# A change to a kernel

A Trainium2 kernel in Tile. Each change is traced through the code before it is run; then its result is given, and at the end why.

## The inputs

From the reference program:

~~~python
D_MODEL = 1024
BATCH = 1
SEQ = 512
DEPTH = 1
GRID_W = 64
CTX_LEN = 256
N_MOD = 6
EPS = 1e-6
NEG_INF = -1e30
D_MIX = D_MODEL
NA_HEAD_DIM = 64
D_NA = D_MIX // 2
NA_HEADS = D_NA // NA_HEAD_DIM
NA_WIN_H = 8
NA_WIN_W = 16
RPB_H = 2 * NA_WIN_H - 1
RPB_W = 2 * NA_WIN_W - 1
D_HY = D_MIX // 4
HY_ORDER = 2
HY_SHORT = 3
HY_EMB = 33
HY_FILT = 64
HY_FAST_DECAY = 0.3
HY_SLOW_DECAY = 1.5
HY_TARGET = 1e-2
D_CF = D_MIX - D_NA - D_HY
CF_KERNEL = 31
D_IN = 3 * D_NA + (HY_ORDER + 1) * D_HY + 2 * D_CF
N_EXPERTS = 16
EC_CAPACITY = 2
EXPERT_FF = 2 * D_MODEL
kernel_name = 'hybrid_na_hyena_conformer_ecmoe_dit'
~~~

The reference program's inputs, by name, type and shape:

~~~text
x: float32 [1, 512, 1024]
c: float32 [1, 1024]
ctx: float32 [1, 256, 1024]
c_ctx: float32 [1024]
w_mod: float32 [1, 1024, 6144]
b_mod: float32 [1, 6144]
norm1_g: float32 [1, 1024]
norm2_g: float32 [1, 1024]
w_in: float32 [1, 1024, 2816]
na_rpb: float32 [1, 8, 15, 31]
hy_short_w: float32 [1, 3, 768]
hy_short_b: float32 [1, 768]
hy_filt_w1: float32 [1, 33, 64]
hy_filt_b1: float32 [1, 64]
hy_filt_freq: float32 [1, 64]
hy_filt_w2: float32 [1, 64, 64]
hy_filt_b2: float32 [1, 64]
hy_filt_w3: float32 [1, 64, 1024]
hy_bias_d: float32 [1, 2, 256]
cf_dw_w: float32 [1, 31, 256]
cf_dw_b: float32 [1, 256]
cf_ln_g: float32 [1, 256]
cf_ln_b: float32 [1, 256]
w_out: float32 [1, 1024, 1024]
router_w: float32 [1, 1024, 16]
expert_w1: float32 [1, 16, 1024, 2048]
expert_w3: float32 [1, 16, 1024, 2048]
expert_w2: float32 [1, 16, 2048, 1024]
final_norm_g: float32 [1024]
~~~

## The kernel

This version passes the check below. Parts that the changes do not touch are left out, as marked.

~~~python
import math
from collections import deque
from contextlib import ExitStack
import concourse.bass as bass
import concourse.tile as tile
from concourse import mybir
from concourse._compat import with_exitstack
FT = mybir.dt.float32
FR = mybir.dt.float32r
I32 = mybir.dt.int32
U32 = mybir.dt.uint32
AF = mybir.ActivationFunctionType
OP = mybir.AluOpType
AX = mybir.AxisListType
PSUM = bass.MemoryType.PSUM
DRAM = bass.MemoryType.DRAM
D = 1024
S = 512
NCTX = 256
E = 16
CAP = 64
FF = 2048
EPS = 1e-6
NU = 21
RPBW = 63
P1 = {}
# ... lines 27 to 29 left out
    P1[_name] = slice(_n, _n + _w)
    _n += _w
P1N = _n
C1 = {}
_n = 0
for _name, _w in (("id", 128), ("e0", 128), ("e32", 128), ("e2", 128), ("sel", 384), ("mask", 96)):
    C1[_name] = slice(_n, _n + _w)
    _n += _w
C1N = _n
KB = [0, 8, 24, 32]
TYPE = [0, 1, 1, 2]
OFF = [15, 7, -1]
@with_exitstack
def hybrid_kernel(ctx: ExitStack, tc: tile.TileContext, a, out: bass.AP):
    nc = tc.nc
    ctx.enter_context(tc.manual_schedule())
    small = ctx.enter_context(tc.tile_pool(name="small", bufs=1))
    big = ctx.enter_context(tc.tile_pool(name="big", bufs=NU))
    work = ctx.enter_context(tc.tile_pool(name="work", bufs=6))
    psum = ctx.enter_context(tc.tile_pool(name="psum", bufs=2, space=PSUM))
    dram = ctx.enter_context(tc.tile_pool(name="dram", bufs=1, space=DRAM))
    used = [0]
    ready = {}
    limit = [6]
    trace = []
    def U(name, dt=FT):
        used[0] += 1
        trace.append((name, used[0], len(ready)))
        assert used[0] <= NU, (name, trace[-60:])
        return big.tile([128, 2048], dt, name=name, tag="U")
    loads = deque()
    def pump(keep=0):
        while loads and used[0] < NU - keep and len(ready) < limit[0]:
            loads.popleft()()
    def free(k=1, keep=0):
        used[0] -= k
        pump(keep)
    def free_only(k=1):
        used[0] -= k
    def psA(name="psA"):
        return psum.tile([128, 512], FT, name=name, tag="A", bufs=4)
    def psT(name="psT"):
        return psum.tile([128, 512], FT, name=name, tag="T", bufs=2)
    def psY(name="psY"):
        return psum.tile([128, 512], FT, name=name, tag="Y", bufs=2)
    def W(name="w", dt=FT):
        return work.tile([128, 514], dt, name=name, tag="w")[:, 0:512]
    mm = nc.tensor.matmul
    alt = [0]
    def copy(out_, in_):
        alt[0] ^= 1
        if alt[0]:
            nc.scalar.activation(out_, in_, AF.Copy)
        else:
            nc.vector.tensor_copy(out_, in_)
    p1 = small.tile([128, P1N], FT, name="p1")
    nc.scalar.dma_start(p1, a["p1"])
    c1 = small.tile([128, C1N], FT, name="c1")
    nc.scalar.dma_start(c1, a["c1"])
    ident = c1[:, C1["id"]]
    bmod = small.tile([32, 512], FT, name="bmod", tag="s2")
    nc.scalar.dma_start(bmod, a["bmod"])
    eps = small.tile([128, 1], FT, name="eps")
    nc.vector.memset(eps, EPS)
    ones = small.tile([128, 128], FT, name="ones")
    nc.vector.memset(ones, 1.0 / 256.0)
    iota = small.tile([128, 512], FT, name="iota")
    nc.gpsimd.iota(iota.rearrange("p (c r) -> p c r", r=8), pattern=[[1, 64], [64, 8]], base=0,
                   channel_multiplier=0, allow_small_or_imprecise_dtypes=True)
    g1bc = small.tile([128, D], FT, name="g1bc")
    g2h = small.tile([128, 512], FT, name="g2h")
    A1 = small.tile([128, 2, 8], FT, name="A1")
    B1 = small.tile([128, 2, 8], FT, name="B1")
    A2 = small.tile([128, 8], FT, name="A2")
    B2 = small.tile([128, 8], FT, name="B2")
    def small_t(name, n, dt=FT, bufs=4):
        return work.tile([128, n], dt, name=name, tag=name, bufs=bufs)
    def rsqrt_mean(dst, ss, n):
        v = small_t("rv", n)
        t = small_t("rt", n)
        y = small_t("ry", n, I32)
        nc.vector.tensor_scalar(v, ss, 1.0 / D, EPS, op0=OP.mult, op1=OP.add)
        nc.vector.tensor_scalar(y, v.bitcast(I32), -0.5, 1597463007.0, op0=OP.mult, op1=OP.add)
        yf = y.bitcast(FT)
        for i in range(3):
            nc.vector.tensor_mul(t, yf, yf)
            nc.vector.tensor_mul(t, t, v)
            nc.vector.tensor_scalar(t, t, -0.5, 1.5, op0=OP.mult, op1=OP.add)
            nc.vector.tensor_mul(dst if i == 2 else yf, yf, t)
    x = a["x"].rearrange("(r c) d -> c r d", r=8)
    o_rows = out.rearrange("(r c) d -> c r d", r=8)
    def load(key, src, view=lambda t: t):
        def go():
            t = U("ld")
            nc.sync.dma_start(view(t), src)
            ready[key] = t
        loads.append(go)
    def take(key):
        while key not in ready:
            assert loads and used[0] < NU, key
            loads.popleft()()
        return ready.pop(key)
    def load_x(tag, i):
        def go():
            t = U("ld")
            for h in range(2):
                b = 2 * i + h
                nc.sync.dma_start(t[:, h * D:(h + 1) * D], x[16 * b:16 * b + 16])
            ready[tag, i] = t
        loads.append(go)
    v512 = lambda t: t.rearrange("p (k n) -> p k n", n=512)
    load_x("x", 0)
    load_x("x", 1)
    def load_dz():
        t = U("ld")
        nc.sync.dma_start(t[:, :1024].rearrange("p (j n) -> p j n", n=256),
                          a["decay"].rearrange("(j p) n -> p j n", p=128))
        nc.sync.dma_start(t[0:33, 1024:1536], a["zt"])
        nc.sync.dma_start(t[0:1, 1536:2048], a["drow"])
        ready["dz"] = t
    loads.append(load_dz)
    def load_w3():
        t = U("ld")
        nc.sync.dma_start(t[0:64, :1024], a["fw3"])
        ready["fw3"] = t
    loads.append(load_w3)
    load("dc", a["dftc"].rearrange("(j p) f -> p j f", p=128), v512)
    load("ds", a["dfts"].rearrange("(j p) f -> p j f", p=128), v512)
    def load_wm(g, k):
        load(("wm", g, k), a["w_mod"][k * 128:(k + 1) * 128, g * 2048:(g + 1) * 2048])
    def load_win(c, u):
        n, c0 = CH[c]
        w_in = a["w_in"][:, c0:c0 + n]
        kk = 2048 // n
        load(("win", c, u), w_in[u * kk * 128:(u + 1) * kk * 128].rearrange("(k p) n -> p k n", p=128),
             lambda t: t.rearrange("p (k n) -> p k n", n=n))
    CH = {"cf": (512, 2304), "hy0": (512, 1536), "hy1": (256, 2048), "q": (512, 0), "k": (512, 512), "v": (512, 1024)}
# ... lines 167 to 170 left out
    for k in range(8):
        load_wm(1, k)
        if k == 5:
            load_win("hy0", 0)
    for k in range(8):
        load_wm(2, k)
        if k == 2:
            load_win("hy0", 1)
        if k == 6:
            load_win("hy1", 0)
    load("wf", a["wf"].rearrange("(j p) m f -> p j (m f)", p=128), lambda t: t.rearrange("p (j n) -> p j n", n=1024))
    load("wi", a["wi"].rearrange("(j p) m t -> p j (m t)", p=128), v512)
    load_win("q", 0)
    load_win("q", 1)
# ... lines 185 to 190 left out
    def load_g(i):
        def go():
            t = U("ld")
            for h in range(4):
                src = bass.AP(tensor=rp.tensor, offset=rp.offset + (4 * i + h) * 15 * RPBW,
                              ap=[[1, 16], [RPBW, 8], [1, 7 * RPBW + 48]])
                nc.gpsimd.dma_start(t[:, h * 512:h * 512 + 7 * RPBW + 48], src)
            ready["g", i] = t
        loads.append(go)
# ... lines 200 to 206 left out
    for e in range(E):
        for k in range(8):
            load(("w1", e, k), a["w1"][e, k * 128:(k + 1) * 128, :])
            load(("w3", e, k), a["w3"][e, k * 128:(k + 1) * 128, :])
        for j in range(8):
            load(("w2", e, j), a["w2"][e, j * 256:(j + 1) * 256].rearrange("(k p) n -> p k n", p=128),
                 lambda t: t.rearrange("p (k n) -> p k n", n=1024))
    def norm_rows(src, n, dst, ss, name):
        for i in range(n):
            nc.scalar.activation(dst[i], src[i], AF.Square, accum_out=ss[:, i:i + 1])
        rs = small.tile([128, n], FT, name=name)
        rsqrt_mean(rs, ss[:, :n], n)
        for i in range(n):
            nc.vector.tensor_scalar(dst[i], src[i], rs[:, i:i + 1], None, op0=OP.mult)
    xa = [take(("x", 0)), take(("x", 1))]
    ss = small.tile([128, 4], FT, name="ssx")
    xn = [U("xn0"), U("xn1")]
    pump(8)
    half = lambda t, i: t[:, i * D:(i + 1) * D]
    norm_rows([half(xa[b // 2], b % 2) for b in range(4)], 4, [half(xn[b // 2], b % 2) for b in range(4)], ss, "rsx")
    free_only(2)
    hr = [U("hr0"), U("hr1")]
    def transpose_rows(src, n, dst, ncol):
        for i in range(n):
            for k4 in range(2):
                p = psT("pT")
                for k in range(4):
                    nc.tensor.transpose(p[:, k * 128:(k + 1) * 128],
                                        src[i][:, (4 * k4 + k) * 128:(4 * k4 + k + 1) * 128], ident)
                copy(dst(k4)[:, :, i * 128:(i + 1) * 128], p.rearrange("p (k n) -> p k n", n=128))
    transpose_rows([half(xn[b // 2], b % 2) for b in range(4)], 4, lambda k4: v512(hr[k4]), 512)
    free_only(2)
    sc2 = small.tile([128, 2, 8], FT, name="sc2")
    nc.scalar.activation(sc2.rearrange("p v k -> p (v k)"), p1[:, 0:16], AF.Silu)
    SC = small.tile([128, 8, 32], FT, name="SC")
    nc.vector.tensor_copy(SC.rearrange("p k (v n) -> p v k n", v=2),
# ... lines 243 to 247 left out
    TWO_PI = 2 * math.pi
    C_HI = 6.28125
    C_MID = float(int((TWO_PI - C_HI) * 2 ** 21)) / 2 ** 21
    C_LO = TWO_PI - C_HI - C_MID
    MAGIC = 12582912.0
    def filt_layer(dst, w, rhs, b):
        ps = psA("pF")
        mm(ps[0:64], w, rhs, start=True, stop=True)
        arg = W("arg")
        n = W("nper")
        nc.vector.tensor_scalar(arg[0:64], ps[0:64], b, ffr, op0=OP.add, op1=OP.mult)
        nc.vector.tensor_scalar(n[0:64], arg[0:64], 1.0 / TWO_PI, MAGIC, op0=OP.mult, op1=OP.add)
        nc.vector.tensor_scalar(n[0:64], n[0:64], MAGIC, None, op0=OP.subtract)
        for cst in (C_HI, C_MID, C_LO):
            nc.vector.scalar_tensor_tensor(arg[0:64], n[0:64], -cst, arg[0:64], op0=OP.mult, op1=OP.add)
        nc.vector.tensor_scalar(arg[0:64], arg[0:64], 3.1415925, -3.1415925, op0=OP.min, op1=OP.max)
        nc.scalar.activation(dst, arg[0:64], AF.Sin)
# ... lines 265 to 287 left out
    K = [U("K0"), U("K1")]
    for f in range(4):
        for ri, (mat, rhs) in enumerate(((dc, sm), (ds, df))):
# ... lines 291 to 293 left out
            for o in range(2):
                copy(K[o][:, (2 * f + ri) * 256:(2 * f + ri + 1) * 256], ps[:, o * 256:(o + 1) * 256])
    free_only(4)
    pump(8)
    def adaln(g):
        ps = psY("pM")
        for k in range(8):
            w = take(("wm", g, k))
            for j in range(4):
                mm(ps[32 * j:32 * j + 32], SC[:, k, :], w[:, j * 512:(j + 1) * 512], start=(k == 0), stop=False)
            free_only(1)
            pump(ADA_KEEP[g])
            yield
        sel = c1[0:32, C1["sel"]].rearrange("p (j m) -> p j m", m=32)
        for j in range(4):
            mm(ps[32 * j:32 * j + 32], sel[:, 4 * g + j, :], bmod, start=False, stop=True)
        row = W("mrow")
        nc.scalar.activation(row, ps, AF.Copy)
        yield
        p = psT("pT")
        for blk in range(4):
            nc.tensor.transpose(p[:, blk * 128:(blk + 1) * 128], row[:, blk * 128:(blk + 1) * 128], ident)
        mT = work.tile([128, 4, 8], FT, name="mT", tag="mT", bufs=2)
        nc.vector.tensor_copy(mT, p.rearrange("p (b c n) -> p b c n", b=4, n=16)[:, :, :, 0])
        m4 = mT.rearrange("p b (j v) -> p j v b", v=2)
        def ab(dst, j, v, gain):
            d = dst.rearrange("p (j b) -> p j b", j=2)
            if gain is None:
                nc.vector.tensor_copy(d, m4[:, j:j + 2, v])
            else:
                nc.vector.scalar_tensor_tensor(d, m4[:, j:j + 2, v], 1.0, gain.rearrange("p (j b) -> p j b", j=2),
                                               op0=OP.add, op1=OP.mult)
        def bcast(dst, m):
            q = psY("pB")
            mm(q, m, row, start=True, stop=True)
            copy(dst, q)
        if g == 0:
            for v in range(2):
                ab(B1[:, v], 0, v, None)
                ab(A1[:, v], 2, v, p1[:, P1["n1"]])
        elif g == 1:
            bcast(g1bc[:, 0:512], c1[:, C1["e0"]])
            bcast(g1bc[:, 512:1024], c1[:, C1["e32"]])
            ab(B2, 2, 0, None)
        else:
            ab(A2, 0, 0, p1[:, P1["n2"]])
            bcast(g2h, c1[:, C1["e2"]])
        yield
    ADA_KEEP = [8, 9, 6]
    for _ in adaln(0):
        pass
    def modulate_split(src, n, v, name):
        nu = (8 * n) // 2048
        hi = [U(name + "h", FR) for _ in range(nu)]
        lo = [U(name + "l", FR) for _ in range(nu)]
        per = 2048 // n
        at = lambda t, k: t[k // per].rearrange("p (k n) -> p k n", n=n)[:, k % per]
        for k in range(8):
            nc.vector.tensor_scalar(src(k), src(k), A1[:, v, k:k + 1], B1[:, v, k:k + 1], op0=OP.mult, op1=OP.add)
            nc.scalar.activation(at(hi, k), src(k), AF.Copy)
            nc.vector.tensor_sub(at(lo, k), src(k), at(hi, k).bitcast(FT))
        return (lambda k: at(hi, k)), (lambda k: at(lo, k))
    hh, hl = modulate_split(lambda k: v512(hr[k // 4])[:, k % 4], 512, 0, "h")
    free_only(2)
    pump(6)
    def split(raw, keep):
        hi = U("wh", FR)
        lo = U("wl", FR)
        for i in range(4):
            s = slice(i * 512, (i + 1) * 512)
            nc.scalar.activation(hi[:, s], raw[:, s], AF.Copy)
            nc.gpsimd.tensor_sub(lo[:, s], raw[:, s], hi[:, s].bitcast(FT))
        free(1, keep)
        return hi, lo
    def mm3(ps, l, r, start, stop):
        mm(ps, l[0], r[0], start=start, stop=False)
        mm(ps, l[0], r[1], start=False, stop=False)
        mm(ps, l[1], r[0], start=False, stop=stop)
    mixT = {}
# ... lines 373 to 375 left out
    yc = [v512(ycv)[:, i] for i in range(2)]
    tr = lambda t: t.rearrange("p (r c) -> p c r", r=8)
    cr = lambda t: t.rearrange("p (c r) -> p c r", r=8)
# ... lines 379 to 383 left out
    def evac_cf(m, ps):
        if m >= 2:
            sig[m - 2] = W("sig")
            nc.scalar.activation(sig[m - 2], ps, AF.Sigmoid)
        else:
            nc.vector.tensor_mul(tr(glt[m][:, 15:527]), cr(ps), cr(sig[m]))
    def conv_cf():
        for i in range(2):
            nc.vector.tensor_scalar(yc[i], glt[i][:, 0:512], cw[:, i, 0:1],
                                    p1[:, P1["cb"].start + i:P1["cb"].start + i + 1], op0=OP.mult, op1=OP.add)
            for j in range(1, 31):
                nc.vector.scalar_tensor_tensor(yc[i], glt[i][:, j:j + 512], cw[:, i, j:j + 1], yc[i],
                                               op0=OP.mult, op1=OP.add)
                if j % 2 == 0:
                    yield
    def ln_cf():
        ps = psY("pL")
# ... lines 401 to 408 left out
        ps = psY("pL")
# ... lines 410 to 412 left out
        rs = W("rs")
        nc.scalar.activation(sd, ps, AF.Sqrt, bias=eps)
        nc.vector.reciprocal(rs, sd)
        mixT[1] = U("mixT1")
        for i in range(2):
            nc.vector.tensor_mul(yc[i], yc[i], rs)
            nc.scalar.activation(cr(v512(mixT[1])[:, 2 + i]), tr(yc[i]), AF.Silu,
                                 scale=p1[:, P1["lg"].start + i:P1["lg"].start + i + 1],
                                 bias=p1[:, P1["lb"].start + i:P1["lb"].start + i + 1])
        free_only(2)
        yield
    sw = p1[:, P1["sw"]].rearrange("p (i k) -> p i k", i=6)
    hx = [None, None, None]
    def evac_hy(i, ps):
# ... lines 427 to 430 left out
        u = work.tile([128, 514], FT, name="u", tag="w")
# ... lines 432 to 439 left out
    def hyena():
# ... lines 441 to 444 left out
        for o in range(2):
# ... lines 446 to 461 left out
            Y = U("Y")
# ... lines 463 to 477 left out
            for i in range(2):
# ... lines 479 to 488 left out
                if o == 0:
                    nc.vector.tensor_mul(hz[:, i], cv, gate)
                else:
                    nc.vector.tensor_mul(cr(v512(mixT[1])[:, i]), tr(cv), tr(gate))
                yield
            free_only(1)
        free_only(6)
        pump(PKEEP[0])
    qT = kT = None
    att = {}
    def evac_q(m, ps):
        if m == 0:
            att["q"] = U("qT")
        nc.scalar.activation(v512(att["q"])[:, m], ps, AF.Copy, scale=0.125)
    def evac_k(m, ps):
        if m == 0:
            att["k"] = U("kT")
        copy(v512(att["k"])[:, m], ps)
    def evac_v(b, ps):
        if b == 0:
            att["v"] = U("v")
        copy(v512(att["v"])[:, b], ps)
    PKEEP = [0]
    def project(c, ntile, evac, order=None, ctx_part=None, keep=0):
        n, _ = CH[c]
        pss = {}
        nu = 2 if n == 512 else 1
        kk = 8 // nu
        parts = []
        for u in range(nu):
            raw = take(("win", c, u))
            hi, lo = split(raw, keep)
            vw = lambda t: t.rearrange("p (k n) -> p k n", n=n)
            hi, lo = vw(hi), vw(lo)
            parts.append((hi, lo))
            for m in (order or range(ntile)):
                if u == 0:
                    pss[m] = psA("pP")
                for k in range(kk):
                    kg = u * kk + k
                    s = slice(m * 128, (m + 1) * 128)
                    st, sp = kg == 0, kg == 7
                    if c == "v":
                        mm3(pss[m], (hh(kg)[:, s], hl(kg)[:, s]), (hi[:, k], lo[:, k]), st, sp)
                    else:
                        mm3(pss[m], (hi[:, k, s], lo[:, k, s]), (hh(kg), hl(kg)), st, sp)
                if u == nu - 1:
                    evac(m, pss.pop(m))
                yield
            if ctx_part is None:
                free(2, keep)
        if ctx_part is not None:
            yield from ctx_part(parts)
            free(2 * nu, keep)
    def drive(main, *bg):
        bg = [b for b in bg if b is not None]
        for _ in main:
            for b in list(bg):
                if next(b, "end") == "end":
                    bg.remove(b)
        return bg
    def finish(*gens):
        for g in gens:
            for _ in g:
                pass
# ... lines 554 to 563 left out
    def ctx_prep():
# ... lines 565 to 567 left out
        cnr = [half(cn, i) for i in range(2)]
        ssc = small.tile([128, 2], FT, name="ssc")
        norm_rows(rows, 2, cnr, ssc, "rsc")
        free_only(1)
        yield
        hcr = U("hcr")
        v256 = hcr.rearrange("p (k n) -> p k n", n=256)
        transpose_rows(cnr, 2, lambda k4: v256[:, 4 * k4:4 * k4 + 4], 256)
        free_only(1)
        yield
        att["hc"] = modulate_split(lambda k: v256[:, k], 256, 1, "hc")
        free_only(1)
        yield
# ... lines 581 to 584 left out
    kv = {}
    def ctx_k(parts):
        ch, cl = att["hc"]
        kv["c"] = U("kcvc")
        kc = kv["c"][:, 0:1024].rearrange("p (m n) -> p m n", n=256)
        for m2 in range(2):
# ... lines 591 to 597 left out
            copy(kc[:, 2 * m2:2 * m2 + 2], ps)
    def ctx_v(parts):
        ch, cl = att["hc"]
        vc = kv["c"][:, 1024:2048].rearrange("p (m n) -> p m n", n=512)
        for j in range(2):
            ps = psA("pC")
            s = slice(j * 128, (j + 1) * 128)
            for kg in range(8):
                hi, lo = parts[kg // 4]
                mm3(ps, (ch(kg)[:, s], cl(kg)[:, s]), (hi[:, kg % 4], lo[:, kg % 4]), kg == 0, kg == 7)
                if kg == 3:
                    yield
            copy(vc[:, j], ps)
            yield
    finish(project("k", 4, evac_k, ctx_part=ctx_k, keep=6))
    finish(project("v", 4, evac_v, ctx_part=ctx_v, keep=4))
    free_only(6)
    vodd = U("vodd")
    vv = v512(att["v"])
    vo = v512(vodd)
    for i in range(3):
# ... lines 619 to 624 left out
    TM = [U(f"tm{i}") for i in range(3)]
# ... lines 626 to 636 left out
    mixT[0] = U("mixT0")
# ... lines 638 to 640 left out
    wov = [w.rearrange("p (k n) -> p k n", n=1024) for w in wo]
    xblk = lambda b: xr[b // 2][:, (b % 2) * D:(b % 2 + 1) * D]
    scratch = dram.tile([S, D], FT, name="xn2")
    scr = scratch.rearrange("(r c) d -> c r d", r=8)
    affT = small.tile([16, 512], FT, name="affT", tag="s2")
    def scores(b, h):
        hp, pr = h // 2, slice(64 * (h % 2), 64 * (h % 2) + 64)
        ps = psA("pS")
        mm(ps[:, 0:256], qT[pr, hp, 128 * b:128 * b + 128], kT[pr, hp, 8 * KB[b]:8 * KB[b] + 256], start=True, stop=True)
        mm(ps[:, 256:512], qT[pr, hp, 128 * b:128 * b + 128], kc[pr, hp], start=True, stop=True)
        p = W("P")
        m2 = small_t("m2", 4, bufs=6)
        nc.vector.tensor_tensor_reduce(out=p[:, 0:256], in0=ps[:, 0:256], in1=tmv(TYPE[b], h), scale=1.0, scalar=-3e38,
                                       op0=OP.add, op1=OP.max, accum_out=m2[:, 0:1])
        nc.vector.reduce_max(m2[:, 1:2], ps[:, 256:512], axis=AX.X)
        nc.vector.tensor_scalar(m2[:, 2:3], m2[:, 0:1], m2[:, 1:2], -1.0, op0=OP.max, op1=OP.mult)
        s2 = small_t("s2", 4, bufs=6)
        nc.scalar.activation(p[:, 0:256], p[:, 0:256], AF.Exp, bias=m2[:, 2:3], accum_out=s2[:, 0:1])
        nc.scalar.activation(p[:, 256:512], ps[:, 256:512], AF.Exp, bias=m2[:, 2:3], accum_out=s2[:, 1:2])
        nc.vector.tensor_add(s2[:, 2:3], s2[:, 0:1], s2[:, 1:2])
        nc.vector.reciprocal(s2[:, 3:4], s2[:, 2:3])
        nc.vector.tensor_scalar(p, p, s2[:, 3:4], None, op0=OP.mult)
        return p
    def ptrans(p):
        t = psT("pT")
        for i in range(4):
            nc.tensor.transpose(t[:, i * 128:(i + 1) * 128], p[:, i * 128:(i + 1) * 128], ident)
        pt = W("PT")
        copy(pt, t)
        return pt
    def av(b, hp, pts):
        ps = psY("pO")
        for i in range(4):
            for s in range(2):
                h = 2 * hp + s
                v = vblk(KB[b] + 16 * i) if i < 2 else vc[:, i - 2]
                mm(ps[64 * s:64 * s + 64, 0:128], v[:, 64 * h:64 * h + 64], pts[s][:, i * 128:(i + 1) * 128],
                   start=(i == 0), stop=(i == 3))
        copy(v512(mixT[0])[:, hp, 128 * b:128 * b + 128], ps[:, 0:128])
    def attention(b):
        ps = deque()
        pend = deque()
        for h in range(10):
            if h < 8:
                ps.append(scores(b, h))
            if h >= 2:
                pend.append(ptrans(ps.popleft()))
                if len(pend) == 2:
                    av(b, (h - 2) // 2, [pend.popleft(), pend.popleft()])
    def out_proj(b):
        for n in range(2):
            ps = psA("pX")
            ks = [4, 5, 6, 7, 0, 1, 2, 3]
            for i, k in enumerate(ks):
                mm(ps, v512(mixT[k // 4])[:, k % 4, 128 * b:128 * b + 128], wov[k // 2][:, k % 2, n * 512:(n + 1) * 512],
                   start=(i == 0), stop=(i == 7))
            s = slice(n * 512, (n + 1) * 512)
            t = W("t")
            nc.vector.tensor_mul(t, ps, g1bc[:, s])
            nc.vector.tensor_add(xblk(b)[:, s], xblk(b)[:, s], t)
    def route(b):
        rt = U("route")
        xn2 = rt[:, 0:D]
        s1 = small_t("s1", 1)
        nc.scalar.activation(xn2, xblk(b), AF.Square, accum_out=s1)
        rs = small_t("r1", 1)
        rsqrt_mean(rs, s1, 1)
        nc.vector.tensor_scalar(xn2, xblk(b), rs, None, op0=OP.mult)
        nc.gpsimd.dma_start(scr[16 * b:16 * b + 16], xn2)
        h2 = rt[:, D:2 * D].rearrange("p (k n) -> p k n", k=8)
        for k4 in range(2):
            p = psT("pT")
            for k in range(4):
                nc.tensor.transpose(p[:, k * 128:(k + 1) * 128], xn2[:, (4 * k4 + k) * 128:(4 * k4 + k + 1) * 128], ident)
            for k in range(4):
                modulate2(h2[:, 4 * k4 + k], p[:, k * 128:(k + 1) * 128], 4 * k4 + k)
        free_only(1)
        pl = psY("pR")
        rw = p1[:, P1["rw"]].rearrange("p (k e) -> p k e", e=16)
        for k in range(8):
            mm(pl[0:16, 0:128], rw[:, k], h2[:, k], start=(k == 0), stop=(k == 7))
        lt = small_t("lt", 128, bufs=2)
        nc.scalar.activation(lt[0:16], pl[0:16, 0:128], AF.Copy)
        p2 = psY("pR")
        nc.tensor.transpose(p2[:, 0:16], lt[0:16, :], ident[0:16, 0:16])
        mx = small_t("mx", 2)
        nc.vector.reduce_max(mx[:, 0:1], p2[:, 0:16], axis=AX.X)
        nc.vector.tensor_scalar(mx[:, 1:2], mx[:, 0:1], -1.0, None, op0=OP.mult)
        ex = small_t("ex", 16)
        sm_ = small_t("sme", 2)
        nc.scalar.activation(ex, p2[:, 0:16], AF.Exp, bias=mx[:, 1:2], accum_out=sm_[:, 0:1])
        nc.vector.reciprocal(sm_[:, 1:2], sm_[:, 0:1])
        nc.vector.tensor_scalar(ex, ex, sm_[:, 1:2], None, op0=OP.mult)
        p3 = psY("pR")
        nc.tensor.transpose(p3[0:16, 0:128], ex, ident)
        nc.vector.tensor_copy(affT.rearrange("e (r c) -> e c r", r=8)[:, 16 * b:16 * b + 16],
                              p3[0:16, 0:128].rearrange("e (c r) -> e c r", r=8))
    def modulate2(dst, src, k):
        alt[0] ^= 1
        if alt[0]:
            nc.scalar.activation(dst, src, AF.Identity, scale=A2[:, k:k + 1], bias=B2[:, k:k + 1])
        else:
            nc.vector.tensor_scalar(dst, src, A2[:, k:k + 1], B2[:, k:k + 1], op0=OP.mult, op1=OP.add)
    for b in range(4):
        attention(b)
        if b:
            out_proj(b - 1)
            route(b - 1)
    free_only(8)
    out_proj(3)
    free_only(6)
    pump(5)
    route(3)
    vals = small.tile([16, 2, CAP], FT, name="vals")
    idx = small.tile([16, CAP], U32, name="idx")
    for r in range(CAP // 8):
        s = slice(8 * r, 8 * r + 8)
        nc.vector.max(vals[:, 0, s], affT)
        nc.vector.max_index(idx[:, s], vals[:, 0, s], affT)
        if r < CAP // 8 - 1:
            nc.vector.match_replace(out=affT, in_to_replace=vals[:, 0, s], in_values=affT, imm_value=-1.0)
    idxf = small.tile([16, 2, CAP], FT, name="idxf")
    for i in range(2):
        nc.vector.tensor_copy(idxf[:, i], idx)
    nc.vector.tensor_copy(vals[:, 1], vals[:, 0])
    pi = psY("pI")
    nc.tensor.transpose(pi[:, 0:16], idxf.rearrange("e a b -> e (a b)"), ident[0:16, 0:16])
    nc.tensor.transpose(pi[:, 16:32], vals.rearrange("e a b -> e (a b)"), ident[0:16, 0:16])
    ig = small.tile([128, 32], FT, name="ig")
    nc.vector.tensor_copy(ig, pi[:, 0:32])
    idxp = small.tile([128, 8], I32, name="idxp")
# ... lines 772 to 774 left out
    def gather(i):
        xgs[i] = U("xg")
        nc.gpsimd.indirect_dma_start(out=xgs[i][:, 0:D], out_offset=None, in_=scratch[:, :],
                                     in_offset=bass.IndirectOffsetOnAxis(ap=idxp[:, i:i + 1], axis=0))
    def pair_T(i):
        xg = xgs.pop(i)
        xT = xg[:, D:2 * D].rearrange("p (k n) -> p k n", k=8)
        for k4 in range(2):
            p = psT("pT")
            for k in range(4):
                nc.tensor.transpose(p[:, k * 128:(k + 1) * 128], xg[:, (4 * k4 + k) * 128:(4 * k4 + k + 1) * 128], ident)
            for k in range(4):
                modulate2(xT[:, 4 * k4 + k], p[:, k * 128:(k + 1) * 128], 4 * k4 + k)
        xTs[i] = xT
    def scatter(e, yg, oh):
        for c in range(4):
            for h in range(2):
                pr = slice(64 * h, 64 * h + 64)
                ps = psT("pZ")
                mm(ps, oh[pr, 128 * c:128 * c + 128], yg[pr], start=True, stop=True)
                dst = xblk(c)[:, 512 * h:512 * h + 512]
                nc.vector.tensor_add(dst, dst, ps)
# ... lines 797 to 801 left out
    for e in range(E):
        xT = xTs[e // 2]
# ... lines 804 to 826 left out
        for f in range(4):
# ... lines 828 to 831 left out
            sl = work.tile([128, 4, 64], FT, name="sl", tag="sl", bufs=2)
# ... lines 833 to 835 left out
        py = psY("py")
        for j in range(8):
            w2 = take(("w2", e, j))
            for i in range(2):
                f = 2 * j + i
                for h in range(2):
                    mm(py[64 * h:64 * h + 64], hT[:, f], w2[:, i * 1024 + 512 * h:i * 1024 + 512 * h + 512],
                       start=(f == 0), stop=(f == 15))
            free(1, 2)
        yg = W("yg")
        nc.vector.scalar_tensor_tensor(yg, py, ig[:, 16 + e:17 + e], g2h, op0=OP.mult, op1=OP.mult)
        prev = (e, yg, oh)
    fg = U("fg")
    nc.scalar.dma_start(fg[:, :D], bass.AP(tensor=a["fng"].tensor, offset=a["fng"].offset, ap=[[0, 128], [1, D]]))
    scatter(*prev)
    for b in range(4):
        o = half(U("o"), 0)
        s1 = small_t("s1", 1)
        nc.scalar.activation(o, xblk(b), AF.Square, accum_out=s1)
        rs = small_t("r1", 1)
        rsqrt_mean(rs, s1, 1)
        nc.vector.scalar_tensor_tensor(o, xblk(b), rs, fg[:, :D], op0=OP.mult, op1=OP.mult)
        nc.sync.dma_start(o_rows[16 * b:16 * b + 16], o)
def _constants():
    import numpy as np
    f32 = np.float32
    f = np.arange(512)
    th = lambda t2: np.pi * (((2 * f[:, None] + 1) * t2[None, :]) % 4096) / 2048.0
    sg = np.where(f % 2 == 0, 1.0, -1.0)[:, None]
    j2 = 2 * np.arange(512)
    dftc = np.cos(th(j2)).T
    dfts = (sg * np.sin(th(j2))).T
    h2 = 2 * np.arange(256) + 1
    wp = np.cos(th(h2)) + sg * np.sin(th(h2))
    wm = np.cos(th(h2)) - sg * np.sin(th(h2))
    wf = np.stack([wp.T, wm.T], axis=1)
    wi = np.stack([wp, wm], axis=1) / 1024.0
    pos = np.arange(512, dtype=f32)[:, None]
    t = pos / f32(511)
    fb = np.linspace(1e-4, 15, 16, dtype=f32)[None, :]
    ang = (fb * f32(2.0 * math.pi) * pos / f32(512)).astype(f32)
    z = np.concatenate([t, np.cos(ang), -np.sin(ang)], axis=-1).astype(f32)
    rate = np.abs(np.linspace(math.log(1e-2) / 1.5, math.log(1e-2) / 0.3, 256, dtype=f32))
    decay = np.exp((-t * rate).astype(f32))
    c1 = np.zeros((128, C1N), f32)
    c1[:, C1["id"]] = np.eye(128)
    c1[0, C1["e0"]] = 1
    c1[32, C1["e32"]] = 1
    e2 = np.zeros((128, 128))
    e2[64, :64] = 1
    e2[96, 64:] = 1
    c1[:, C1["e2"]] = e2
    sel = np.zeros((128, 12, 32))
    for j in range(12):
        sel[j, j] = 1
    c1[:, C1["sel"]] = sel.reshape(128, -1)
    mask = np.zeros((128, 3, 32))
    for ty, b in enumerate((0, 1, 3)):
        for p in range(128):
            col = 16 * b + p // 8
            lo = min(max(col - 8, 0), 48)
            key = KB[b] + np.arange(32)
            mask[p, ty] = np.where((key >= lo) & (key < lo + 16), 0.0, -1e30)
    c1[:, C1["mask"]] = mask.reshape(128, -1)
    return {k: np.ascontiguousarray(v.astype(f32)) for k, v in
            dict(dftc=dftc, dfts=dfts, wf=wf, wi=wi, zt=z.T, decay=decay, c1=c1).items()}
# ... lines 902 to 904 left out
    p1 = np.zeros((128, P1N), f32)
# ... lines 906 to 920 left out
    bmod = np.zeros((32, 512), f32)
# ... lines 922 to 928 left out
_OUTS = [((512, 1024), 'float32')]
def kernel(**inputs):
# ... lines 931 to 939 left out
    for name, v in host.items():
        v = _np.ascontiguousarray(v)
        arrays[f"in_{name}_dram"] = v
        args[name] = nc.dram_tensor(f"in_{name}_dram", v.shape, _mybir.dt.from_np(v.dtype), kind="ExternalInput").ap()
    shape, dtype = _OUTS[0]
    o = nc.dram_tensor("out_0_dram", shape, _mybir.dt.from_np(_np.dtype(dtype)), kind="ExternalOutput").ap()
# ... lines 946 to 950 left out
~~~

## The check

Each version is built for the chip and then run in the instruction-level simulator with its race detector on. The run must end, and the outputs must be finite and agree with the reference within bounds. A version can fail by a data race, a semaphore race, a deadlock, NaN or inf, wrong values, a read of memory that it has not written, or a refusal by the build. The simulator fills memory that was never written with NaN and refuses most reads of bytes that still belong to an earlier tile. Tile gives a tile its slot at its first write; tiles of one tag take their slots in the order in which the code first writes them, while other ready work may be reordered; a deadlock over slots is found when the kernel is built. The race detector takes semaphore waits and drains, with what follows from them, as order. Queue order serves between TensorE's matmuls and transposes, except in the row-tile case below; on another engine it does not order a compute instruction's write after an earlier compute instruction's read, whatever the distance. It also counts as data races, when nothing orders them, two engines on one PSUM bank and 32-partition quadrant, reads included; two matmuls from different row tiles of one tiling mode into one bank and quadrant; and two Pool instructions in which different Q7 cores both read or both write the same 16 partitions, the cores being counted from each operand's start partition. A wait on an engine's compute instruction covers its earlier compute instructions. Most reads of SBUF or PSUM bytes last written under another tensor's name are refused, padding included.

## Change 1, to the kernel above

~~~diff
--- before.py
+++ after.py
@@ -42,7 +42,6 @@
 @with_exitstack
 def hybrid_kernel(ctx: ExitStack, tc: tile.TileContext, a, out: bass.AP):
     nc = tc.nc
-    ctx.enter_context(tc.manual_schedule())
     small = ctx.enter_context(tc.tile_pool(name="small", bufs=1))
     big = ctx.enter_context(tc.tile_pool(name="big", bufs=NU))
     work = ctx.enter_context(tc.tile_pool(name="work", bufs=6))
@@ -50,7 +49,7 @@
     dram = ctx.enter_context(tc.tile_pool(name="dram", bufs=1, space=DRAM))
     used = [0]
     ready = {}
-    limit = [6]
+    limit = [12]
     trace = []
     def U(name, dt=FT):
         used[0] += 1
@@ -94,14 +93,15 @@
     ones = small.tile([128, 128], FT, name="ones")
     nc.vector.memset(ones, 1.0 / 256.0)
     iota = small.tile([128, 512], FT, name="iota")
-    nc.gpsimd.iota(iota.rearrange("p (c r) -> p c r", r=8), pattern=[[1, 64], [64, 8]], base=0,
-                   channel_multiplier=0, allow_small_or_imprecise_dtypes=True)
+    nc.gpsimd.iota(iota, pattern=[[1, 512]], base=0, channel_multiplier=0, allow_small_or_imprecise_dtypes=True)
     g1bc = small.tile([128, D], FT, name="g1bc")
     g2h = small.tile([128, 512], FT, name="g2h")
     A1 = small.tile([128, 2, 8], FT, name="A1")
     B1 = small.tile([128, 2, 8], FT, name="B1")
     A2 = small.tile([128, 8], FT, name="A2")
     B2 = small.tile([128, 8], FT, name="B2")
+    rwA = small.tile([128, 8, 16], FT, name="rwA")
+    rwB = small.tile([128, 16], FT, name="rwB")
     def small_t(name, n, dt=FT, bufs=4):
         return work.tile([128, n], dt, name=name, tag=name, bufs=bufs)
     def rsqrt_mean(dst, ss, n):
@@ -116,8 +116,7 @@
             nc.vector.tensor_mul(t, t, v)
             nc.vector.tensor_scalar(t, t, -0.5, 1.5, op0=OP.mult, op1=OP.add)
             nc.vector.tensor_mul(dst if i == 2 else yf, yf, t)
-    x = a["x"].rearrange("(r c) d -> c r d", r=8)
-    o_rows = out.rearrange("(r c) d -> c r d", r=8)
+    x = a["x"].rearrange("(b p) d -> p b d", p=128)
     def load(key, src, view=lambda t: t):
         def go():
             t = U("ld")
@@ -132,31 +131,35 @@
     def load_x(tag, i):
         def go():
             t = U("ld")
-            for h in range(2):
-                b = 2 * i + h
-                nc.sync.dma_start(t[:, h * D:(h + 1) * D], x[16 * b:16 * b + 16])
+            nc.sync.dma_start(t.rearrange("p (b d) -> p b d", b=2), x[:, 2 * i:2 * i + 2])
             ready[tag, i] = t
         loads.append(go)
     v512 = lambda t: t.rearrange("p (k n) -> p k n", n=512)
-    load_x("x", 0)
-    load_x("x", 1)
     def load_dz():
         t = U("ld")
+        nc.sync.dma_start(t[0:33, 1024:1536], a["zt"])
+        nc.sync.dma_start(t[0:1, 1536:2048], a["drow"])
         nc.sync.dma_start(t[:, :1024].rearrange("p (j n) -> p j n", n=256),
                           a["decay"].rearrange("(j p) n -> p j n", p=128))
-        nc.sync.dma_start(t[0:33, 1024:1536], a["zt"])
-        nc.sync.dma_start(t[0:1, 1536:2048], a["drow"])
         ready["dz"] = t
     loads.append(load_dz)
+    load_x("x", 0)
     def load_w3():
         t = U("ld")
         nc.sync.dma_start(t[0:64, :1024], a["fw3"])
         ready["fw3"] = t
     loads.append(load_w3)
+    load_x("x", 1)
     load("dc", a["dftc"].rearrange("(j p) f -> p j f", p=128), v512)
     load("ds", a["dfts"].rearrange("(j p) f -> p j f", p=128), v512)
     def load_wm(g, k):
-        load(("wm", g, k), a["w_mod"][k * 128:(k + 1) * 128, g * 2048:(g + 1) * 2048])
+        c0 = 512 * ADA_C0[g]
+        if g < 2:
+            load(("wm", g, k), a["w_mod"][k * 128:(k + 1) * 128, c0:c0 + 2048])
+        else:
+            load(("wm", g, k), a["w_mod"][k * 256:(k + 1) * 256, c0:c0 + 1024].rearrange("(k p) n -> p k n", p=128),
+                 lambda t: t.rearrange("p (k n) -> p k n", n=1024))
+    ADA_C0 = [0, 4, 8, 10]
     def load_win(c, u):
         n, c0 = CH[c]
         w_in = a["w_in"][:, c0:c0 + n]
@@ -172,11 +175,10 @@
         load_wm(1, k)
         if k == 5:
             load_win("hy0", 0)
-    for k in range(8):
+    load_win("hy0", 1)
+    for k in range(4):
         load_wm(2, k)
-        if k == 2:
-            load_win("hy0", 1)
-        if k == 6:
+        if k == 1:
             load_win("hy1", 0)
     load("wf", a["wf"].rearrange("(j p) m f -> p j (m f)", p=128), lambda t: t.rearrange("p (j n) -> p j n", n=1024))
     load("wi", a["wi"].rearrange("(j p) m t -> p j (m t)", p=128), v512)
@@ -208,6 +210,9 @@
         for k in range(8):
             load(("w1", e, k), a["w1"][e, k * 128:(k + 1) * 128, :])
             load(("w3", e, k), a["w3"][e, k * 128:(k + 1) * 128, :])
+        if e == 0:
+            for k in range(4):
+                load_wm(3, k)
         for j in range(8):
             load(("w2", e, j), a["w2"][e, j * 256:(j + 1) * 256].rearrange("(k p) n -> p k n", p=128),
                  lambda t: t.rearrange("p (k n) -> p k n", n=1024))
@@ -233,8 +238,10 @@
                 for k in range(4):
                     nc.tensor.transpose(p[:, k * 128:(k + 1) * 128],
                                         src[i][:, (4 * k4 + k) * 128:(4 * k4 + k + 1) * 128], ident)
-                copy(dst(k4)[:, :, i * 128:(i + 1) * 128], p.rearrange("p (k n) -> p k n", n=128))
-    transpose_rows([half(xn[b // 2], b % 2) for b in range(4)], 4, lambda k4: v512(hr[k4]), 512)
+                copy(dst(k4, i), p.rearrange("p (k n) -> p k n", n=128) if n == 2 else
+                     p.rearrange("p (k r c) -> p k r c", r=2, c=64))
+    transpose_rows([half(xn[b // 2], b % 2) for b in range(4)], 4,
+                   lambda k4, b: v512(hr[k4]).rearrange("p k (c r) -> p k r c", r=8)[:, :, 2 * b:2 * b + 2], 512)
     free_only(2)
     sc2 = small.tile([128, 2, 8], FT, name="sc2")
     nc.scalar.activation(sc2.rearrange("p v k -> p (v k)"), p1[:, 0:16], AF.Silu)
@@ -296,25 +303,42 @@
     free_only(4)
     pump(8)
     def adaln(g):
+        ncol, c0 = ADA[g]
         ps = psY("pM")
+        j0 = 2 if g == 3 else 0
+        per = 2048 // (512 * ncol)
         for k in range(8):
-            w = take(("wm", g, k))
-            for j in range(4):
-                mm(ps[32 * j:32 * j + 32], SC[:, k, :], w[:, j * 512:(j + 1) * 512], start=(k == 0), stop=False)
-            free_only(1)
-            pump(ADA_KEEP[g])
-            yield
+            if k % per == 0:
+                w = take(("wm", g, k // per)).rearrange("p (k j n) -> p k j n", k=per, n=512)
+            for j in range(ncol):
+                q = 32 * (j0 + j)
+                mm(ps[q:q + 32], SC[:, k, :], w[:, k % per, j], start=(k == 0), stop=False)
+            if k % per == per - 1:
+                free_only(1)
+                pump(ADA_KEEP[g])
+                yield
         sel = c1[0:32, C1["sel"]].rearrange("p (j m) -> p j m", m=32)
-        for j in range(4):
-            mm(ps[32 * j:32 * j + 32], sel[:, 4 * g + j, :], bmod, start=False, stop=True)
+        for j in range(ncol):
+            q = 32 * (j0 + j)
+            mm(ps[q:q + 32], sel[:, c0 + j, :], bmod, start=False, stop=True)
         row = W("mrow")
-        nc.scalar.activation(row, ps, AF.Copy)
+        pr = slice(32 * j0, 32 * (j0 + ncol))
+        nc.scalar.activation(row[pr], ps[pr], AF.Copy)
         yield
+        def bcast(dst, m):
+            q = psY("pB")
+            mm(q, m[pr], row[pr], start=True, stop=True)
+            copy(dst, q)
+        if g == 3:
+            bcast(g2h, c1[:, C1["e2"]])
+            return
         p = psT("pT")
+        nr = 32 * ncol
         for blk in range(4):
-            nc.tensor.transpose(p[:, blk * 128:(blk + 1) * 128], row[:, blk * 128:(blk + 1) * 128], ident)
+            nc.tensor.transpose(p[:, blk * nr:(blk + 1) * nr], row[pr, blk * 128:(blk + 1) * 128], ident[pr, pr])
         mT = work.tile([128, 4, 8], FT, name="mT", tag="mT", bufs=2)
-        nc.vector.tensor_copy(mT, p.rearrange("p (b c n) -> p b c n", b=4, n=16)[:, :, :, 0])
+        nc.vector.tensor_copy(mT[:, :, 0:2 * ncol],
+                              p[:, 0:4 * nr].rearrange("p (b c n) -> p b c n", b=4, n=16)[:, :, :, 0])
         m4 = mT.rearrange("p b (j v) -> p j v b", v=2)
         def ab(dst, j, v, gain):
             d = dst.rearrange("p (j b) -> p j b", j=2)
@@ -323,10 +347,6 @@
             else:
                 nc.vector.scalar_tensor_tensor(d, m4[:, j:j + 2, v], 1.0, gain.rearrange("p (j b) -> p j b", j=2),
                                                op0=OP.add, op1=OP.mult)
-        def bcast(dst, m):
-            q = psY("pB")
-            mm(q, m, row, start=True, stop=True)
-            copy(dst, q)
         if g == 0:
             for v in range(2):
                 ab(B1[:, v], 0, v, None)
@@ -337,9 +357,15 @@
             ab(B2, 2, 0, None)
         else:
             ab(A2, 0, 0, p1[:, P1["n2"]])
-            bcast(g2h, c1[:, C1["e2"]])
+            rw = p1[:, P1["rw"]].rearrange("p (k e) -> p k e", e=16)
+            nc.vector.tensor_mul(rwA, rw, A2[:, :, None].to_broadcast([128, 8, 16]))
+            q = psY("pB")
+            for k in range(8):
+                mm(q[:, 0:16], B2[:, k:k + 1].to_broadcast([128, 128]), rw[:, k], start=(k == 0), stop=(k == 7))
+            nc.vector.tensor_copy(rwB, q[:, 0:16])
         yield
-    ADA_KEEP = [8, 9, 6]
+    ADA_KEEP = [6, 9, 9, 3]
+    ADA = [(4, 0), (4, 4), (2, 8), (2, 10)]
     for _ in adaln(0):
         pass
     def modulate_split(src, n, v, name):
@@ -416,7 +442,7 @@
         mixT[1] = U("mixT1")
         for i in range(2):
             nc.vector.tensor_mul(yc[i], yc[i], rs)
-            nc.scalar.activation(cr(v512(mixT[1])[:, 2 + i]), tr(yc[i]), AF.Silu,
+            nc.scalar.activation(v512(mixT[1])[:, 2 + i], yc[i], AF.Silu,
                                  scale=p1[:, P1["lg"].start + i:P1["lg"].start + i + 1],
                                  bias=p1[:, P1["lb"].start + i:P1["lb"].start + i + 1])
         free_only(2)
@@ -489,7 +515,7 @@
                 if o == 0:
                     nc.vector.tensor_mul(hz[:, i], cv, gate)
                 else:
-                    nc.vector.tensor_mul(cr(v512(mixT[1])[:, i]), tr(cv), tr(gate))
+                    nc.vector.tensor_mul(v512(mixT[1])[:, i], cv, gate)
                 yield
             free_only(1)
         free_only(6)
@@ -508,7 +534,7 @@
         if b == 0:
             att["v"] = U("v")
         copy(v512(att["v"])[:, b], ps)
-    PKEEP = [0]
+    PKEEP = [11]
     def project(c, ntile, evac, order=None, ctx_part=None, keep=0):
         n, _ = CH[c]
         pss = {}
@@ -572,7 +598,7 @@
         yield
         hcr = U("hcr")
         v256 = hcr.rearrange("p (k n) -> p k n", n=256)
-        transpose_rows(cnr, 2, lambda k4: v256[:, 4 * k4:4 * k4 + 4], 256)
+        transpose_rows(cnr, 2, lambda k4, i: v256[:, 4 * k4:4 * k4 + 4, 128 * i:128 * i + 128], 256)
         free_only(1)
         yield
         att["hc"] = modulate_split(lambda k: v256[:, k], 256, 1, "hc")
@@ -609,8 +635,8 @@
                     yield
             copy(vc[:, j], ps)
             yield
-    finish(project("k", 4, evac_k, ctx_part=ctx_k, keep=6))
-    finish(project("v", 4, evac_v, ctx_part=ctx_v, keep=4))
+    finish(project("k", 4, evac_k, ctx_part=ctx_k, keep=8))
+    finish(project("v", 4, evac_v, ctx_part=ctx_v, keep=6))
     free_only(6)
     vodd = U("vodd")
     vv = v512(att["v"])
@@ -641,7 +667,6 @@
     wov = [w.rearrange("p (k n) -> p k n", n=1024) for w in wo]
     xblk = lambda b: xr[b // 2][:, (b % 2) * D:(b % 2 + 1) * D]
     scratch = dram.tile([S, D], FT, name="xn2")
-    scr = scratch.rearrange("(r c) d -> c r d", r=8)
     affT = small.tile([16, 512], FT, name="affT", tag="s2")
     def scores(b, h):
         hp, pr = h // 2, slice(64 * (h % 2), 64 * (h % 2) + 64)
@@ -676,7 +701,7 @@
                 v = vblk(KB[b] + 16 * i) if i < 2 else vc[:, i - 2]
                 mm(ps[64 * s:64 * s + 64, 0:128], v[:, 64 * h:64 * h + 64], pts[s][:, i * 128:(i + 1) * 128],
                    start=(i == 0), stop=(i == 3))
-        copy(v512(mixT[0])[:, hp, 128 * b:128 * b + 128], ps[:, 0:128])
+        copy(tr(v512(mixT[0])[:, hp])[:, 16 * b:16 * b + 16], cr(ps[:, 0:128]))
     def attention(b):
         ps = deque()
         pend = deque()
@@ -705,64 +730,78 @@
         nc.scalar.activation(xn2, xblk(b), AF.Square, accum_out=s1)
         rs = small_t("r1", 1)
         rsqrt_mean(rs, s1, 1)
-        nc.vector.tensor_scalar(xn2, xblk(b), rs, None, op0=OP.mult)
-        nc.gpsimd.dma_start(scr[16 * b:16 * b + 16], xn2)
-        h2 = rt[:, D:2 * D].rearrange("p (k n) -> p k n", k=8)
+        xT = rt[:, D:2 * D].rearrange("p (k n) -> p k n", k=8)
         for k4 in range(2):
             p = psT("pT")
             for k in range(4):
-                nc.tensor.transpose(p[:, k * 128:(k + 1) * 128], xn2[:, (4 * k4 + k) * 128:(4 * k4 + k + 1) * 128], ident)
-            for k in range(4):
-                modulate2(h2[:, 4 * k4 + k], p[:, k * 128:(k + 1) * 128], 4 * k4 + k)
-        free_only(1)
+                nc.tensor.transpose(p[:, k * 128:(k + 1) * 128],
+                                    xblk(b)[:, (4 * k4 + k) * 128:(4 * k4 + k + 1) * 128], ident)
+            copy(xT[:, 4 * k4:4 * k4 + 4], p.rearrange("p (k n) -> p k n", n=128))
         pl = psY("pR")
-        rw = p1[:, P1["rw"]].rearrange("p (k e) -> p k e", e=16)
         for k in range(8):
-            mm(pl[0:16, 0:128], rw[:, k], h2[:, k], start=(k == 0), stop=(k == 7))
+            mm(pl[0:16, 0:128], rwA[:, k], xT[:, k], start=(k == 0), stop=(k == 7))
         lt = small_t("lt", 128, bufs=2)
         nc.scalar.activation(lt[0:16], pl[0:16, 0:128], AF.Copy)
         p2 = psY("pR")
         nc.tensor.transpose(p2[:, 0:16], lt[0:16, :], ident[0:16, 0:16])
+        lg = small_t("lg", 16)
+        nc.vector.scalar_tensor_tensor(lg, p2[:, 0:16], rs, rwB, op0=OP.mult, op1=OP.add)
         mx = small_t("mx", 2)
-        nc.vector.reduce_max(mx[:, 0:1], p2[:, 0:16], axis=AX.X)
+        nc.vector.reduce_max(mx[:, 0:1], lg, axis=AX.X)
         nc.vector.tensor_scalar(mx[:, 1:2], mx[:, 0:1], -1.0, None, op0=OP.mult)
         ex = small_t("ex", 16)
         sm_ = small_t("sme", 2)
-        nc.scalar.activation(ex, p2[:, 0:16], AF.Exp, bias=mx[:, 1:2], accum_out=sm_[:, 0:1])
+        nc.scalar.activation(ex, lg, AF.Exp, bias=mx[:, 1:2], accum_out=sm_[:, 0:1])
         nc.vector.reciprocal(sm_[:, 1:2], sm_[:, 0:1])
         nc.vector.tensor_scalar(ex, ex, sm_[:, 1:2], None, op0=OP.mult)
         p3 = psY("pR")
         nc.tensor.transpose(p3[0:16, 0:128], ex, ident)
-        nc.vector.tensor_copy(affT.rearrange("e (r c) -> e c r", r=8)[:, 16 * b:16 * b + 16],
-                              p3[0:16, 0:128].rearrange("e (c r) -> e c r", r=8))
+        nc.vector.tensor_copy(affT[:, 128 * b:128 * b + 128], p3[0:16, 0:128])
+        nc.vector.tensor_scalar(xn2, xblk(b), rs, None, op0=OP.mult)
+        nc.gpsimd.dma_start(scratch[128 * b:128 * b + 128], xn2)
+        free(1, KEEP_R[0])
     def modulate2(dst, src, k):
         alt[0] ^= 1
         if alt[0]:
             nc.scalar.activation(dst, src, AF.Identity, scale=A2[:, k:k + 1], bias=B2[:, k:k + 1])
         else:
             nc.vector.tensor_scalar(dst, src, A2[:, k:k + 1], B2[:, k:k + 1], op0=OP.mult, op1=OP.add)
+    vals = small.tile([16, 2, CAP], FT, name="vals")
+    idxf = small.tile([16, 2, CAP], FT, name="idxf")
+    lv = [small.tile([16, CAP], FT, name=f"lv{i}") for i in range(2)]
+    li = [small.tile([16, CAP], U32, name=f"li{i}") for i in range(2)]
+    lf = [small.tile([16, CAP], FT, name=f"lf{i}") for i in range(2)]
+    def best(i, t0, t1):
+        src = affT[:, t0:t1]
+        for r in range(CAP // 8):
+            s = slice(8 * r, 8 * r + 8)
+            nc.vector.max(lv[i][:, s], src)
+            nc.vector.max_index(li[i][:, s], lv[i][:, s], src)
+            if r < CAP // 8 - 1:
+                nc.vector.match_replace(out=src, in_to_replace=lv[i][:, s], in_values=src, imm_value=-1.0)
+        nc.vector.tensor_scalar(lf[i], li[i], float(t0), None, op0=OP.add)
+    KEEP_R = [4]
     for b in range(4):
         attention(b)
-        if b:
-            out_proj(b - 1)
-            route(b - 1)
-    free_only(8)
-    out_proj(3)
-    free_only(6)
-    pump(5)
-    route(3)
-    vals = small.tile([16, 2, CAP], FT, name="vals")
-    idx = small.tile([16, CAP], U32, name="idx")
-    for r in range(CAP // 8):
-        s = slice(8 * r, 8 * r + 8)
-        nc.vector.max(vals[:, 0, s], affT)
-        nc.vector.max_index(idx[:, s], vals[:, 0, s], affT)
-        if r < CAP // 8 - 1:
-            nc.vector.match_replace(out=affT, in_to_replace=vals[:, 0, s], in_values=affT, imm_value=-1.0)
-    idxf = small.tile([16, 2, CAP], FT, name="idxf")
-    for i in range(2):
-        nc.vector.tensor_copy(idxf[:, i], idx)
-    nc.vector.tensor_copy(vals[:, 1], vals[:, 0])
+    free(8, 10)
+    for b in range(4):
+        if b == 3:
+            KEEP_R[0] = 3
+        out_proj(b)
+        if b == 3:
+            free(6, 4)
+        route(b)
+        if b == 2:
+            best(0, 0, 384)
+    best(1, 384, 512)
+    sel = small.tile([16, CAP], FT, name="sel")
+    bc = lambda t: t[:, None, :].to_broadcast([16, 2, CAP])
+    rv = lambda t: t[:, ::-1]
+    nc.vector.tensor_tensor(sel, lv[0], rv(lv[1]), op=OP.is_ge)
+    nc.vector.tensor_sub(lf[0], lf[0], rv(lf[1]))
+    nc.vector.tensor_mul(sel, sel, lf[0])
+    nc.vector.tensor_tensor(idxf, bc(sel), rv(lf[1])[:, None, :].to_broadcast([16, 2, CAP]), op=OP.add)
+    nc.vector.tensor_tensor(vals, bc(lv[0]), rv(lv[1])[:, None, :].to_broadcast([16, 2, CAP]), op=OP.max)
     pi = psY("pI")
     nc.tensor.transpose(pi[:, 0:16], idxf.rearrange("e a b -> e (a b)"), ident[0:16, 0:16])
     nc.tensor.transpose(pi[:, 16:32], vals.rearrange("e a b -> e (a b)"), ident[0:16, 0:16])
@@ -842,6 +881,9 @@
                     mm(py[64 * h:64 * h + 64], hT[:, f], w2[:, i * 1024 + 512 * h:i * 1024 + 512 * h + 512],
                        start=(f == 0), stop=(f == 15))
             free(1, 2)
+        if e == 0:
+            for _ in adaln(3):
+                pass
         yg = W("yg")
         nc.vector.scalar_tensor_tensor(yg, py, ig[:, 16 + e:17 + e], g2h, op0=OP.mult, op1=OP.mult)
         prev = (e, yg, oh)
@@ -855,7 +897,7 @@
         rs = small_t("r1", 1)
         rsqrt_mean(rs, s1, 1)
         nc.vector.scalar_tensor_tensor(o, xblk(b), rs, fg[:, :D], op0=OP.mult, op1=OP.mult)
-        nc.sync.dma_start(o_rows[16 * b:16 * b + 16], o)
+        nc.sync.dma_start(out[128 * b:128 * b + 128], o)
 def _constants():
     import numpy as np
     f32 = np.float32
~~~

### Trace

1. The hunks, in order.
 - `manual_schedule()` removed; `limit` 6→12.
 - iota now plain 0..511 in [128,512]; new small tiles `rwA` and `rwB`.
 - x and out are loaded and stored as natural 128-row blocks; load order of dz, x and fw3 changes.
 - `load_wm` splits group 2 into groups 2 and 3 (1024 columns, two k per tile); `wm 3` loads sit among expert 0's weights.
 - `transpose_rows` writes permuted columns into `hr`.
 - `adaln` takes partial column tiles; `bcast` uses partition slices; `rwA`/`rwB` are built for g=2.
 - mixT writes are in natural order; `av` scatters through `tr`.
 - `route` uses raw x transposes with `rwA`; top-k is split into 384 and 128 tokens and then merged.
 - `adaln(3)` runs in expert 0.

2. Token order. x block b holds tokens 128b..128b+127, with token = 64r+c and r in {2b,2b+1}. `p.rearrange("p (k r c) -> p k r c", r=2, c=64)` goes to `hr` viewed as `(c r)` with r=2b..2b+1, so hr column is 8c+r. This is the old column-major layout, which q, k and v use. The view is [128,4,2,64] on both sides, four dims with partition. Order closes.

3. mixT. `yc` and `cv` are natural, since the old code applied `tr` on read and `cr` on write: `cr(dst)=tr(src)` means dst column 8c+r = src 64r+c. The new write is straight. In `av`, query columns 128b..128b+127 are c=16b..16b+15 with r inner; `tr(mixT)[:,16b:16b+16]` is [p,c,r] and `cr(ps)` is [p,16,8], so the token lands at 64r+c. `out_proj(b)` then reads natural columns from all four attention blocks, so every attention must precede it; the new loops do that. `xr` is loaded through `load_x`, natural. Gate and residual agree.

4. adaln g=2. `per = 2048//1024 = 2`, `w` is [p,2,2,512], and matmuls go to partitions 0 and 32 over k=0..7. Tiles taken: k//2 = 0..3, and four are loaded. Bias `sel[:, 8+j]` for j=0,1. `row[0:64]` is written and `pr` is 0..64. Transposes take [64,128] with `ident[0:64,0:64]` into 64 columns each, 256 in total. `p[:,0:256]` as b=4, n=16 gives c=4, matching `mT[:,:,0:4]`. `m4[:, 0:2, 0]` reads mT columns 0..3 with stride 2, both written. The unwritten mT[:, :, 4:8] is not read. This closes.

5. adaln g=3. j0=2, so partitions 64 and 96 of `ps`; `pr` = 64:128. `bcast` uses `m[64:128]` against `row[64:128]`, K=64 at row start 64. e2 has rows 64 and 96, so the g2h halves come from those rows. The old g=2 had j=2,3 at 64 and 96 with columns 10 and 11; `sel[:,10+j]` and c0 = 512*10 agree. Is `mm(ps[96:128])` with a 32-partition output at 96 legal? The old code wrote it too, with `32 * j`, and the Trainium skill gives column tiles at 0/32/64/96. Legal.

6. adaln g=1: four columns, `wm` at 512*4=2048, as before. `e0` and `e32` contract over all 128 rows of a fully written `row`. `B2` comes from j=2,3: unchanged.

7. rwA = rw * A2: [128,8,16] on both sides. rwB: stationary `B2[:, k:k+1].to_broadcast([128,128])`, moving rw[:,k] with N=16, giving sum_d B2·rw on every partition. Stationary with step 0: the FWL column step range stated by the Trainium skill's TensorE page is -1,023 to 1,024, so 0 lies inside. B2 is written by adaln(1). Does adaln(1) run before adaln(2)? The consumers are in omitted driver lines; the load order is 1 then 2. The old A2/B2 had no such reader in adaln(2).

8. route. Logits = rs·(x·(A2 rw)) + B2·rw, which equals modulate(rs·x)·rw. `lt` transposed gives p2 [128 tokens,16]; rs is [128,1]; `lg` SBUF, one PSUM input. `xn2` first holds squares, then the scaled row, then the DMA to `scratch[128b..]`. Gather indices are now natural, and iota is natural, so `oh` matches natural tokens, and `scatter(c)` adds to xblk(c). Consistent.

9. Slots. The question is `used` against NU=21 and deadlock. `free(8,10)` pumps after attention, `KEEP_R` = 4 leaves four, and route needs one U at a time. `free(6,4)` before route(3) leaves at least four spare, so `U("route")` fits. After route(3), keep 3; `gather` uses U. Loads go up to 12 ready. At `adaln(3)`, `wm 3` keys lie between w1/w3 and w2 of expert 0, but adaln(3) is taken after all the w2 takes of e=0. Those four tiles hold slots through the w2 loop while w2 loads behind them: `take` of w2 needs `used < NU`. Persistent tiles are xr (2), hT (1) and xg tiles (some), plus four; room remains unless ready fills. Under `free(1,2)` each freed slot lets more load in FIFO order, so the needed key is always next or already ready. `limit` 12 minus four leaves eight for w2. No cycle arises.

10. Slot order in the scheduler. wm-3 tiles are first written in code order by DMA, and their readers depend only on SC and PSUM "Y". In e=0, `py` holds one Y slot (bufs=2) while adaln(3) takes "pM" and then "pB". pM takes the second slot and is released after the Copy into row; pB then needs a slot. Rotation by order gives pB the slot of py if strictly round-robin, and py's reader, `yg`, needs g2h from pB. The language of pools says slots are allocated "from free pool", so the freed pM slot serves pB. No wait on py follows; the worry is settled by that rule.

11. Merge. Top 64 of 384 (descending) and top 64 of 128 reversed: max(lv0[i], lv1[63-i]) is the bitonic top 64 of the union. `lf` adds t0; sel·(lf0−rev lf1)+rev lf1 picks the index. li is U32 into FP32 output with `max_index` on `affT[:,384:512]`; t0=384 added. In best(0), `match_replace` works on 0:384 only while route(3) writes 384:512. The name `sel` at top level and inside adaln is distinct scope: adaln's local `sel` assignment keeps it local. Yet `vals[...]` with two-input `bc(lv[0])` and a reversed broadcast is an ordinary access pattern. Ties: index choice is irrelevant to the sum.

12. Race side. With `manual_schedule()` gone, the scheduler may reorder, but semaphores stay automatic. Row-tile conflicts: `bcast` g=3 alone in its bank, K=64. `scores` packs two matmuls of one row tile in a bank, unchanged. Does `av` or `scatter` mix row tiles? scatter gives each h its own psT. `affT` shares tag "s2" with bmod (bufs=1): affT's first write is in route(0), and its slot is released only after bmod's last reader. adaln(3) now reads `bmod` in `sel[:, c0 + j, :], bmod` in expert 0, after affT has been written.

13. Following that: `bmod = small.tile(..., tag="s2")` and `affT = small.tile([16,512], ..., tag="s2")` share one slot. affT's first write must wait for bmod's release, which depends on all accessors, adaln(3) included. Those matmuls accumulate into `pM`; they need only the `wm 3` tiles, SC and sel. But the wm-3 loads take big slots behind expert 0's w1/w3, and tag-U tiles are first written in code order. Between lie 16 w1/w3 tiles, freed only when expert 0's matmuls run on gathered xT, which need idxp, which needs affT. affT waits on bmod, bmod on adaln(3), adaln(3) on the wm-3 slots, those on w1/w3 of expert 0. With `limit` 12, `gather(0)`'s xg is first written ahead of the wm-3 tiles, and xg needs idxp, so the cycle closes. The build also puts expert 0's PE work and `py` ahead in code order.

14. Is there an escape? Lines 160s and 770s are left out, but neither tile's tag appears changed in the diff: no hunk touches `bmod` or `affT` declarations. The release of bmod cannot come before its last read, so the cycle stands on every schedule.

15. Forecast: the values, layouts and merge close, and the one fault met first is the shared "s2" slot, where `affT` waits for a `bmod` that expert 0 still has to read. A deadlock over slots, found at build, is expected.

Verdict before the run: it deadlocks (chance of passing: 6 in 100).

### Result

The version deadlocked.

~~~text
DeadlockException: Deadlock detected!
Tile affT_1837 (needed by I-2760, InstTensorCopy from kernel.py::759) is waiting for a slot of tag 's2' of pool 'small' (bufs=1); all of that tag's slots are held by bmod_73.
Tile pR_2917 (needed by I-2918, InstMatmult from kernel.py::742) is waiting for a slot of tag 'Y' of pool 'psum' (bufs=2); all of that tag's slots are held by pR_2758, pR_2855.
If the tiles on a line above must be live at the same time, raise bufs= for their tag or give some of them another tag.
  line 988, in kernel: with _tile.TileContext(nc) as tc:
~~~

## Trying a fix

Step 13 found it: `affT_1837` waits for the single `s2` slot held by `bmod_73`, which `adaln(3)` still reads. `pR_2758` and `pR_2855` filling tag `Y` follow from that wait. The repair separates `bmod` and pairs `affT` with `g2h`, first written after `affT` dies.

~~~diff
--- before.py
+++ after.py
@@ -87,5 +87,5 @@
     nc.scalar.dma_start(c1, a["c1"])
     ident = c1[:, C1["id"]]
-    bmod = small.tile([32, 512], FT, name="bmod", tag="s2")
+    bmod = small.tile([32, 512], FT, name="bmod")
     nc.scalar.dma_start(bmod, a["bmod"])
     eps = small.tile([128, 1], FT, name="eps")
@@ -96,5 +96,5 @@
     nc.gpsimd.iota(iota, pattern=[[1, 512]], base=0, channel_multiplier=0, allow_small_or_imprecise_dtypes=True)
     g1bc = small.tile([128, D], FT, name="g1bc")
-    g2h = small.tile([128, 512], FT, name="g2h")
+    g2h = small.tile([128, 512], FT, name="g2h", tag="s2")
     A1 = small.tile([128, 2, 8], FT, name="A1")
     B1 = small.tile([128, 2, 8], FT, name="B1")
~~~

`affT` no longer waits on `bmod`. `g2h` gets its slot at the copy in `adaln(3)`, after `best(1)` has read `affT` for the last time, so no cycle returns. The printed slots still total two of 2 KiB per partition. The risks are a hidden wait between `py`, `pM` and `pB` over two `Y` slots, big slots around the group 3 loads, and value or race faults that the first deadlock kept unseen. Chance of passing: 77 in 100.

The patched version passed the check.

The run confirms that two tag changes let the version build and pass; it was not run on a chip. The patch cures the fault for the check. It gives up no overlap: `pM` of `adaln(3)` follows `pI` in tag `Y`, and `pI` is written from values that the last read of `affT` supplies, so `g2h` came later anyway.

## Why change 1 failed

The rule that decides the case is that a tile sharing a tag with bufs=1 gets its slot only after every reader of the earlier tile, wherever in the code the last one stands. It comes from Tile's slot allocation, which the message reports.

Before the change, `adaln(2)` was the last reader of `bmod`, and `route` used the `A2` that `adaln(2)` makes. So `bmod` was dead before `affT` was first written.

The order that closes the cycle is that of tag `Y`: the `pM` of `adaln(3)` is first written after all the routing tiles of that tag. A `p3` in `route` is released only by the copy into `affT`, and that copy waits for the reader of `bmod` behind `pM`. The loads of group 3 are not needed to close it.

On a chip. The build stops while the instructions are being ordered, so no program exists and nothing reaches a chip.

The trace in hindsight. Steps 12 and 13 decided it: the shared "s2" tag and the late read of `bmod`. Step 13 closes its cycle through the tag-U slots of the wm-3 loads, which is not the route that the build reports: the message names no tag-U wait, only 's2' and 'Y'. Its "they need only the `wm 3` tiles, SC and sel" is false: they also need a slot of tag `Y` for `pM`, and that is the link on which the reported cycle turns. Step 12's "affT's first write is in route(0)" holds.

Step 9's "No cycle arises" was said before `bmod` was considered. Step 10's worry about `py` was not settled by the failing run; the patched version, in which `adaln(3)` stands unchanged, shows that it builds.

Step 7 rested on left-out driver lines, and its FWL step range does not apply: FWL is for weights that are not FP32, and `B2` is `FT`. Step 11's "index choice is irrelevant to the sum" is unsupported, since at a tie the index decides which token the expert serves. Neither bears on this failure.

To carry over. When a change moves the last reader of a tile later, list every other tile that shares its tag and bufs, and check that the next tile's first write is not needed before that reader.
